# A change to a kernel

A Trainium2 kernel in Tile. Each change is traced through the code before it is run; then its result is given, and at the end why.

## The inputs

From the reference program:

~~~python
D_MODEL = 1024
BATCH = 1
SEQ = 2048
DEPTH = 1
DEC_BATCH = 1
DEC_SEQ = 512
PAST_LEN = 128
GRID_W = 64
D_MIX = D_MODEL
N_MIXERS = 4
GROUP_W = D_MIX // N_MIXERS
HEAD_DIM = 64
GROUP_HEADS = GROUP_W // HEAD_DIM
EPS = 1e-6
SGU_CHUNK = 128
DN_HEADS = GROUP_HEADS
DN_DK = HEAD_DIM
DN_DV = HEAD_DIM
DN_CHUNK = 64
CONV_K = 5
DN_CONV_CH = DN_HEADS * (2 * DN_DK + DN_DV)
ATT_HEADS = GROUP_HEADS
ATT_KV_HEADS = 2
ATT_QBLOCK = 128
ROPE_THETA = 10000.0
ROPE_AXIS_DIM = HEAD_DIM // 2
ROPE_FREQS = ROPE_AXIS_DIM // 2
POOL_WINDOWS = (2, 4, 8, 16)
POOL_GROUP = GROUP_W // len(POOL_WINDOWS)
IN_WIDTHS = (
    GROUP_W, GROUP_W, GROUP_W,
    DN_HEADS * DN_DK, DN_HEADS * DN_DK, DN_HEADS * DN_DV,
    DN_HEADS * DN_DV, 2 * DN_HEADS, 2 * DN_HEADS,
    ATT_HEADS * HEAD_DIM, ATT_KV_HEADS * HEAD_DIM,
    ATT_KV_HEADS * HEAD_DIM, ATT_HEADS * HEAD_DIM,
    GROUP_W, GROUP_W,
)
IN_COLS = sum(IN_WIDTHS)
kernel_name = "hybrid_parallel_group_encoder"
~~~

The reference program's inputs, by name, type and shape:

~~~text
x_prompt: float32 [1, 2048, 1024]
x_sample: float32 [1, 512, 1024]
norm_w: float32 [1, 1024]
w_in: float32 [1, 1024, 3088]
sgu_w: float32 [1, 4, 128, 128]
sgu_b: float32 [1, 4, 128]
conv_w: float32 [1, 5, 768]
a_log: float32 [1, 2, 4]
dt_bias: float32 [1, 2, 4]
dn_norm_w: float32 [1, 64]
q_norm_w: float32 [1, 64]
k_norm_w: float32 [1, 64]
pool_w: float32 [1, 4, 64, 64]
pool_scale: float32 [1, 256]
w_out: float32 [1, 1024, 1024]
~~~

## The kernel

This version passes the check below. Parts that the changes do not touch are left out, as marked.

~~~python
from contextlib import ExitStack
import concourse.bass as bass
import concourse.tile as tile
from concourse import mybir
from concourse._compat import with_exitstack
F32 = mybir.dt.float32
F16 = mybir.dt.float16
I32 = mybir.dt.int32
AF = mybir.ActivationFunctionType
ALU = mybir.AluOpType
AX = mybir.AxisListType
PSUM = bass.MemoryType.PSUM
DRAM = bass.MemoryType.DRAM
WS = 256.0
IWS = 1.0 / WS
MS = 1.0 / 16.0
EPS = 1e-6
KSC = 16.0
SSC = 8.0
DSC = 16.0
EARLY = 4
NAA = 5
LAG = 4
KBV = 1
E8 = 4
CVA = 0
REST = 28
PST = 1
LOWER = -2000000
NBB = 0
PAIR = ""
ZT = "tmp"
RT = "tmp"
MID = 3
URG = 4000000
# ... lines 36 to 42 stand in the diff
    def __init__(self, tc, NP, NS, ins, outs):
        self.tc, self.nc = tc, tc.nc
        self.I, self.O = ins, outs
        self.turn, self.pools = {}, []
        self.NP, self.NS = NP, NS
        self.T = NP + NS
        self.NB, self.NT = self.T // 512, self.T // 128
        self.seqs = [(0, NP), (NP, NS)]
        self.first = {s // 512 for s, n in self.seqs}
        self.last = {(s + n) // 512 - 1 for s, n in self.seqs}
    def rsqrt_pool(self, pool, y, x, shape, tag):
        G, V = self.nc.gpsimd, self.nc.vector
        t = pool.tile(shape, F32, tag=tag + "_t", name=tag + "_t", bufs=2)
        V.tensor_scalar(y.bitcast(I32), x.bitcast(I32), -0.5, MAGIC, op0=ALU.mult, op1=ALU.add)
        for _ in range(3):
            G.tensor_tensor(t, y, y, op=ALU.mult)
            G.tensor_tensor(t, t, x, op=ALU.mult)
            G.tensor_scalar(t, t, -0.5, 1.5, op0=ALU.mult, op1=ALU.add)
            G.tensor_tensor(y, t, y, op=ALU.mult)
    def rsqrt(self, pool, y, x, shape, tag):
        V = self.nc.vector
        t = pool.tile(shape, F32, tag=tag + "_t", name=tag + "_t", bufs=2)
        V.tensor_scalar(y.bitcast(I32), x.bitcast(I32), -0.5, MAGIC, op0=ALU.mult, op1=ALU.add)
        for _ in range(3):
            V.tensor_tensor(t, y, y, op=ALU.mult)
            V.scalar_tensor_tensor(t, t, -0.5, x, op0=ALU.mult, op1=ALU.mult)
            last = V.scalar_tensor_tensor(y, t, 1.5, y, op0=ALU.add, op1=ALU.mult)
        return last.ins
    def pool(self, ctx, name, bufs=1, side="left"):
        p = ctx.enter_context(self.tc.tile_pool(name=name, bufs=bufs, side=side, reuse_waits="tile"))
        self.pools.append((name, p))
        return p
    def split3(self, parts, x, V=None):
        V = V or self.nc.vector
        for i, p in enumerate(parts):
            V.tensor_copy(p, x)
            if i < 2:
                V.tensor_tensor(x, x, p, op=ALU.subtract)
    def bank(self, tag, shape, name):
        g = self.BANKS[tag]
        self.turn[tag] = self.turn.get(tag, -1) + 1
        return self.ps.tile(shape, F32, tag=g[self.turn[tag] % len(g)], name=name, bufs=1)
    def split_w(self, pool, src, cols, tag, stage=None):
        nc = self.nc
        t = pool.tile([128, 2, 8, cols], F16, tag=tag, name=tag)
        for c in range(0, cols, 128):
            n = min(128, cols - c)
            w = self.stage() if stage is None else stage
            nc.sync.dma_start(w[:, :, :n], src[:, c:c + n].rearrange("(k p) c -> p k c", p=128))
            self.split_w_sb(t[:, :, :, c:c + n], w[:, :, :n])
        return t
    def stage(self):
        return self.st.tile([128, 8, 128], F32, tag="wst", name="wst")
    def split_w_sb(self, t, w):
        nc = self.nc
        nc.scalar.activation(t[:, 0], w, AF.Copy, scale=WS)
        nc.vector.scalar_tensor_tensor(t[:, 1], w, WS, t[:, 0], op0=ALU.mult, op1=ALU.subtract)
    def mm_fm(self, ps, w, x):
        *_, last = self.mm_parts(ps, w, x)
        return last
    def mm_parts(self, ps, w, x):
        for k in range(8):
            for i, (a, b) in enumerate(((0, 0), (1, 0), (0, 1))):
# ... lines 106 to 108 left out
    def mm_fm2(self, ps, w, x, mid=None):
        for k in range(8):
            for p, v in zip(ps, w):
                for i, (a, b) in enumerate(((0, 0), (1, 0), (0, 1))):
# ... lines 113 to 116 left out
    def consts(self, ctx):
        tc, nc, I = self.tc, self.nc, self.I
# ... lines 119 to 123 left out
        NB, NT = self.NB, self.NT
# ... lines 125 to 130 left out
        self.XL = [d.tile([128, 1024], F32, name=f"xl{b}") for b in range(NB)]
        self.OD = [d.tile([128, 4, 256], F32, name=f"od{b}") for b in range(NB)]
        self.AT = [[d.tile([128, 2, 512], F16, name=f"at{t}_{i}") for i in range(2)] for t in range(NT)]
# ... lines 134 to 136 left out
        self.TT = [[d.tile([128, 2, 512], F16, name=f"tt{t}_{i}") for i in range(2)] for t in range(NT)]
# ... lines 138 to 151 left out
    def late_consts(self, p):
        nc, I, cp = self.nc, self.I, self.cp
# ... lines 154 to 159 left out
        for i, n in enumerate(("negf", "negb")):
            t = cp.tile([128, 128], F16, tag=n + "h", name=n)
            nc.gpsimd.dma_start(t, I[n])
            self.neg.append(t)
# ... lines 164 to 171 left out
    def phase1(self):
        tc, nc, I = self.tc, self.nc, self.I
        V, A, G, PE = nc.vector, nc.scalar, nc.gpsimd, nc.tensor
        NB = self.NB
        with ExitStack() as ctx:
            P = lambda n, b: self.pool(ctx, n, b, "right")
            xp, ho, sp, rp = P("x1", 5), P("h1o", 1), P("s1", 2), P("raw", 2)
            wp, he, ep, gp = P("w1", 1), P("h1e", 1), P("e1", 2), P("gt", 1)
            W, C = {}, {}
# ... lines 181 to 187 left out
            def sgu_consts():
                C["w"] = sgu = gp.tile([128, 4, 128], F32, name="sgu")
                nc.sync.dma_start(sgu, I["sguT"])
                C["b"] = sgb = gp.tile([128, 2, 128], F32, name="sgb")
# ... lines 192 to 202 left out
            def load_x(b):
                xt = []
                def load_xt(k):
# ... lines 206 to 211 left out
                    xt.append(xk)
                if b == 0:
                    r0 = rp.tile([128, 6, 516], F32, tag="raw", name="sq0")
                    x0 = rp.tile([128, 6, 516], F32, tag="raw", name="sq1")
                    sp_ = self.bank("D", [128, 4], "ss0")
# ... lines 217 to 234 left out
                else:
# ... lines 236 to 239 left out
                    ss = sums.pop(b)
# ... lines 241 to 243 left out
                rb = self.bank("D", [128, 512], "rb")
# ... lines 245 to 248 left out
                for k in range(8):
                    stt = V.scalar_tensor_tensor(xt[k], xt[k], self.nw[:, k:k + 1], rb,
                                                 op0=ALU.mult, op1=ALU.mult)
                    act = A.activation(xs[:, 0, k, :], xt[k], AF.Copy)
                    if k == 3:
                        C["stt"], C["act"] = stt.ins, act.ins
                    (V if b == 0 and k % 2 else G).tensor_tensor(xs[:, 1, k, :], xt[k], xs[:, 0, k, :], op=ALU.subtract)
                nc.sync.dma_start(self.XS[b], xs)
                return xs
            def conv(b):
                raw = raws[b]
                sq_ps = self.bank("C", [128, 4, 4], "ssps")
                vs, keys = [], []
                for ct in range(6):
                    cv = ep.tile([128, 512], F32, tag="cv", name="cv")
                    if CVA:
                        A.activation(cv, raw[:, ct, 0:512], AF.Copy, scale=self.convw[:, ct, 0:1])
# ... lines 266 to 270 left out
                    if ct < 4:
# ... lines 272 to 274 left out
                        if not s:
                            keys.append(dst)
                        hl = ep.tile([128, 2, 512], F16, tag="hl", name="hl")
                        A.activation(hl[:, 0], dst, AF.Copy, scale=KSC)
                        V.scalar_tensor_tensor(hl[:, 1], dst, KSC, hl[:, 0], op0=ALU.mult, op1=ALU.subtract)
                        for par in range(2):
                            rows = slice(par * 64, par * 64 + 64)
                            for p in range(3):
                                nc.sync.dma_start(self.KX[b][:, p, :, par * 2 + pair, s, :].rearrange("t d f -> d t f"),
                                                  hl[rows, p % 2].rearrange("d (t f) -> d t f", t=4))
# ... lines 285 to 291 left out
                    else:
                        v = ep.tile([128, 512], F32, tag=f"v{ct}", name="v", bufs=1)
                        C["silu"] = A.activation(v, cv, AF.Silu).ins
                        vs.append(v)
# ... lines 296 to 300 left out
                def turn(t2, parts):
                    tp = self.bank("B", [128, 2, 2, 2, 64], "tp")
                    for i in range(2):
                        for pr in range(2):
                            tt = 2 * t2 + i
                            PE.transpose(tp[:, i, pr].rearrange("p a d -> p (a d)"),
                                         parts[pr][:, tt * 128:(tt + 1) * 128], self.ident)
                    return tp
                for t2 in range(2):
                    tp = turn(t2, keys)
                    sq = ep.tile([128, 2, 4, 64], F32, tag="sq", name="sqk", bufs=1)
                    for i in range(2):
                        A.activation(heads(kv[:, 2 * t2 + i, 0]), turned(tp[:, i]), AF.Copy)
# ... lines 314 to 330 left out
            def qkv(b, xs):
                raw = rp.tile([128, 6, 516], F32, tag="raw", name="raw")
                raws[b] = raw
                for ct in range(6):
                    acc = self.bank("P", [128, 512], "acc")
                    self.mm_fm(acc, get_w(ct), xs)
                    A.activation(raw[:, ct, 2:514], acc, AF.Copy, scale=IWS)
# ... lines 338 to 346 left out
            def tmajor(b, xs):
# ... lines 348 to 352 left out
                for tt in range(4):
                    t = b * 4 + tt
                    acc = self.bank("P", [128, 512], "acct")
# ... lines 356 to 361 left out
                    A.activation(av[:, tt, :], acc[:, 0:256], AF.Copy, scale=IWS)
                    cv3 = acc[:, 256:384].rearrange("p (k d) -> p k d", k=2)
                    A.activation(vt[:, tt, :, 0:64], cv3, AF.Copy, scale=IWS)
                    V.scalar_tensor_tensor(vt[:, tt, :, 65:129], cv3, IWS, vt[:, tt, :, 0:64],
                                           op0=ALU.mult, op1=ALU.subtract)
                    A.activation(self.BA[:, t, :], acc[:, 384:400], AF.Copy, scale=IWS)
# ... lines 368 to 374 left out
                C["r4"] = self.rsqrt(ep, r4, s4, [128, 16], "r4")
# ... lines 376 to 378 left out
            def sgu_mix(b, av):
                for ft in range(2):
                    mx = self.bank("D", [128, 4, 128], "mx")
                    for tt in range(4):
                        for hh in range(2):
                            h = 2 * ft + hh
                            PE.matmul(mx[hh * 64:(hh + 1) * 64, tt, :], av[:, tt, h * 64:(h + 1) * 64],
                                      C["w"][:, h, :], start=True, stop=True)
                    t1 = ep.tile([128, 4, 128], F32, tag="sq", name="t1", bufs=1)
                    V.tensor_tensor(t1, mx, C["b"][:, ft:ft + 1, :].to_broadcast([128, 4, 128]), op=ALU.add)
# ... lines 389 to 396 left out
            with tc.issue_after(C["stt"]), tc.issue_after(C["act"]):
# ... lines 398 to 414 left out
            with tc.issue_after(C["silu"]), tc.issue_after(C["r4"]):
                self.gates(gp)
    def gates(self, p):
        tc, nc, I = self.tc, self.nc, self.I
        V, A, G, PE = nc.vector, nc.scalar, nc.gpsimd, nc.tensor
        n, ts = self.NT, slice(0, self.NT)
# ... lines 421 to 431 left out
        V.tensor_scalar(b, b, 1.0, None, op0=ALU.add)
# ... lines 433 to 435 left out
        V.tensor_tensor(xa, al, bc(dt), op=ALU.add)
        V.scalar_tensor_tensor(e, xa, -1.0, xa, op0=ALU.mult, op1=ALU.min)
        A.activation(e, e, AF.Exp)
        V.tensor_scalar(u, e, 1.0, None, op0=ALU.add)
        A.activation(l, u, AF.Ln)
        V.scalar_tensor_tensor(u, u, -1.0, e, op0=ALU.add, op1=ALU.subtract)
        V.tensor_tensor(l, l, u, op=ALU.subtract)
        V.scalar_tensor_tensor(l, xa, 0.0, l, op0=ALU.max, op1=ALU.add)
# ... lines 444 to 447 left out
        V.tensor_tensor(rk2, rk, rk, op=ALU.mult)
# ... lines 449 to 454 left out
        with tc.issue_after(ln):
            for i in range(2):
                lam = lams[:, :, i * 4:i * 4 + 4]
                for m, dst in ((self.mg[i], self.EG[i]), (self.lg[i], self.KDS[i])):
                    q = self.bank("D", [128, n, 4], "gq")
                    PE.matmul(q, m, g[:, :, i * 4:i * 4 + 4], start=True, stop=True)
                    A.activation(dst[:, ts], q, AF.Exp)
                q = self.bank("D", [128, n, 4], "gc")
                PE.matmul(q, self.mc[i], g[:, :, i * 4:i * 4 + 4], start=True, stop=True)
                V.tensor_tensor(lcj[:, :, i * 4:i * 4 + 4], lcj[:, :, i * 4:i * 4 + 4], q, op=ALU.subtract)
# ... lines 465 to 470 left out
            q = self.bank("D", [128, n, 8], "gtot")
            PE.matmul(q.rearrange("p t c -> p (t c)"), self.ones, g.rearrange("p t c -> p (t c)"), start=True, stop=True)
            A.activation(self.EGT[:, ts], q, AF.Exp)
    SRC = ("bz0", "bz1", "QA", "QB", "C", "D", "cz0", "cz1", "dz0", "dz1", "au0", "au1", "az0", "az1")
    def fold(self):
        nc, I, G, PE, A = self.nc, self.I, self.nc.gpsimd, self.nc.tensor, self.nc.scalar
# ... lines 477 to 480 left out
        for g in range(4):
            r = slice((g % 2) * 64, (g % 2) * 64 + 64)
            nc.sync.dma_start(bd[r, g // 2, r], I["pool_w"][g])
        self.bd = bd
    def weights(self, *names):
        nc, I, PE, A = self.nc, self.I, self.nc.tensor, self.nc.scalar
# ... lines 487 to 491 left out
        fold = {"C": (0, slice(0, 64), slice(64, 128)), "D": (0, slice(64, 128), slice(64, 128)),
                "E": (1, slice(0, 128), slice(0, 128))}
        for n in names:
# ... lines 495 to 497 left out
            if n in fold:
# ... lines 499 to 502 left out
                for kh in range(2):
                    fp = self.bank("F", [128, 4, 128], "foldp")
# ... lines 505 to 507 left out
                    A.activation(w[:, kh * 4:kh * 4 + 4, cd], fp[:, :, 0:m], AF.Copy)
# ... lines 509 to 512 left out
    def phase2(self, names, ep, shared, stop=None):
        tc, nc, I = self.tc, self.nc, self.I
        V, A, G, PE = nc.vector, nc.scalar, nc.gpsimd, nc.tensor
        NB, W = self.NB, self.W2
        if "qw" not in vars(self):
# ... lines 518 to 528 left out
            for h in (4, 2):
                self.rexp.append(wp.tile([3 * h, 128], F16, name=f"rexp{h}"))
# ... lines 531 to 543 left out
        def gate(n, xs, dst, tags, acc=None):
            if acc is None:
                acc = self.bank(tags, [128, 512], "accz")
# ... lines 547 to 549 left out
        def norm_sums(sq, h):
            sb = self.bank("NA", [128, 512], "ssp")
# ... lines 552 to 561 left out
        def norm_turn(r16, h):
            sb = self.bank("NA", [128, 512], "turned")
# ... lines 564 to 567 left out
            A.activation(rt[0:3 * h], sb[0:3 * h, :], AF.Copy)
            return rt
        def norm_spread(rt, h):
            rb = self.bank("NA", [128, 512], "rb")
            PE.matmul(rb, rexp[0 if h == 4 else 1], rt[0:3 * h], start=True, stop=True)
            return rb
        def pool_block(b, f):
            x = pools[f].pop(b)
            lo, hi, every = slice(0, 64), slice(64, 128), slice(0, 128)
# ... lines 577 to 588 left out
            for r, y in ((lo, sg), (hi, sh)):
# ... lines 590 to 593 left out
                V.scalar_tensor_tensor(sg[r, 8:520], y[r, 8:520], pinv[r, f:f + 1], x[r, 8:520],
                                       op0=ALU.mult, op1=ALU.subtract)
# ... lines 596 to 620 left out
        def rope_q(a, c, cs):
# ... lines 622 to 626 left out
            V.tensor_tensor(a, a, t[1], op=ALU.subtract)
            V.tensor_tensor(c, c, t[0], op=ALU.add)
        def finish_q(b, q, rt):
# ... lines 630 to 634 left out
            for i in range(2):
                A.activation(s[:, 0, i], q[i], AF.Copy)
                V.tensor_tensor(s[:, 1, i], q[i], s[:, 0, i], op=ALU.subtract)
# ... lines 638 to 642 left out
        def finish_k(b, kt, rt):
# ... lines 644 to 647 left out
            A.activation(s[:, 0, 0], kt, AF.Copy)
            G.tensor_tensor(s[:, 1, 0], kt, s[:, 0, 0], op=ALU.subtract)
            store_qk(self.KS[b], s)
        def later(ins):
            if late:
                with tc.issue_after(ins):
                    late.pop(0)()
        urgent = lambda: tc.high_priority(offset=URG)
        late = self.late
        def load_xs(b):
            xs = []
            for k in range(8):
                x = self.xp.tile([128, 2, 512], F16, tag="xs2", name="xs2", bufs=8)
                nc.sync.dma_start(x, self.XS[b][:, :, k, :])
                xs.append(x)
            return xs
        def gates(b, xs=None):
            tags = tags_of(b)
            xs = xs or load_xs(b)
            for n in names:
# ... lines 668 to 679 left out
                if n[0] == "a":
                    acc = self.bank(tags, [128, 512], "accu")
# ... lines 682 to 692 left out
        def chain(sq, h, finish):
            st = {}
            def first():
                with urgent():
                    st["r"] = norm_sums(sq, h)
            def turn():
                with urgent():
                    st["r"] = norm_turn(st["r"], h)
            late.extend([first, turn, lambda: finish(st["r"])])
        for b in range(NB if stop is None else stop):
# ... lines 703 to 708 left out
            lo, hi = slice(0, 64), slice(64, 128)
            def col(n):
                acc = self.bank(tags, [128, 512], "accq")
                return acc, self.mm_fm(acc, W[n], xs)
            if "QA" in names or "C" in names:
# ... lines 714 to 716 left out
            if "QA" in names:
                q = [ep.tile([128, 512], F32, tag=f"q{i}", name="q", bufs=1) for i in range(2)]
                sqs = []
                for i, n in enumerate(("QA", "QB")):
                    acc, mm = col(n)
                    sqs.append(tmp512("sq"))
                    A.activation(sqs[i], acc, AF.Square, scale=IWS)
                    A.activation(q[i], acc, AF.Copy, scale=qw[:, i:i + 1])
# ... lines 725 to 728 left out
            if "E" in names:
                acc, mm = col("E")
                raw = new_raw(b, 1)
                A.activation(raw[:, 8:520], acc, AF.Copy, scale=IWS)
                later(mm)
                pool_ready(b, 1)
            if "C" in names:
                kt, ks = [ep.tile([128, 512], F32, tag=f"k{i}", name="k", bufs=1) for i in range(2)]
                raw = new_raw(b, 0)
                ac, ad = (self.bank(tags, [128, 512], "accq") for _ in range(2))
                mm = self.mm_fm2((ac, ad), (W["C"], W["D"]), xs, later)
                A.activation(kt[lo], ac[lo], AF.Copy, scale=IWS)
                A.activation(ks[hi], ac[lo], AF.Copy, scale=IWS)
                A.activation(raw[lo, 8:520], ac[hi], AF.Copy, scale=IWS)
                A.activation(kt[hi], ad[lo], AF.Copy, scale=IWS)
                A.activation(ks[lo], ad[lo], AF.Copy, scale=IWS)
                A.activation(raw[hi, 8:520], ad[hi], AF.Copy, scale=IWS)
# ... lines 746 to 753 left out
        while late and names is not PASS[0]:
            late.pop(0)()
        return gates
    def phase3(self, kp, ap, wp, ep, e5, rest, post):
        tc, nc, I = self.tc, self.nc, self.I
        V, A, G, PE, NB = nc.vector, nc.scalar, nc.gpsimd, nc.tensor, self.NB
        if True:
            wo = []
            for k in range(8):
# ... lines 763 to 765 left out
                A.activation(t[:, 0], w, AF.Copy, scale=WS)
                V.scalar_tensor_tensor(t[:, 1], w, WS, t[:, 0], op0=ALU.mult, op1=ALU.subtract)
                wo.append(t)
# ... lines 769 to 777 left out
            def row_max(seq, b, h):
# ... lines 779 to 783 left out
                for qt in range(4):
                    for sc in range(nsc):
                        mp = self.bank("M" + w0(b), [128, 512], "mp")
# ... lines 787 to 792 left out
                mr = self.bank("M" + w0(b), [128, 512], "mr")
                for qt in range(4):
                    PE.matmul(mr[64:65, qt * 128:qt * 128 + 128], m16[:, qt:qt + 1], self.id16,
                              start=True, stop=True, tile_position=(0, 64))
                A.activation(qb[64:65, :], mr[64:65, :], AF.Copy)
            qs, ocs = {}, {}
            def attn(seq, b, h, nxt):
# ... lines 800 to 804 left out
                qa, qb = qs.pop((b, h))
                O = self.bank("O", [128, 4, 65], "O")
                for st in range(nst):
                    c = slice(st * 128, st * 128 + 128)
                    sp = self.bank("S" + w0(b), [128, 512], "sp")
# ... lines 810 to 815 left out
                    A.activation(p[:, 0], e, AF.Copy)
                    (G if st % E8 == 1 else V).tensor_tensor(p[:, 1], e, p[:, 0], op=ALU.subtract)
                    v = vt[:, st // 4, st % 4, kv]
                    for qt in range(4):
                        q = slice(qt * 128, qt * 128 + 128)
                        for i, (w, a, z) in enumerate(((0, 0, 65), (0, 65, 129), (1, 0, 65))):
                            mm = PE.matmul(O[:, qt, 0:z - a], p[:, w, q], v[:, a:z], start=st == 0 and qt == 0 and i == 0,
                                           stop=st == nst - 1 and i == 2, skip_group_check=True)
# ... lines 824 to 831 left out
                for f in range(2):
                    sz = ap.tile([128, 512], F32, tag="sz3", name="sz3", bufs=1)
                    nc.sync.dma_start(sz, self.SZ[b][2 + f])
                    tp = self.bank("M" + w0(b), [128, 512], "tp3")
# ... lines 836 to 840 left out
            def outproj(b):
                mix = []
                for f in range(8):
# ... lines 844 to 846 left out
                    mix.append(m)
                def units():
                    for tt in range(4):
# ... lines 850 to 853 left out
                        for n in range(2):
                            op = self.bank("X" + str(max(0, b - NB + 3)), [128, 512], "op")
                            for i, k in enumerate((0, 1, 6, 7, 2, 3, 4, 5)):
                                for j, (a, c) in enumerate(((0, 0), (0, 1), (1, 0))):
# ... lines 858 to 868 left out
                queue.append((clock[0] + LAG, units()))
            queue, clock, p5 = [(REST, rest)], [0], []
            def pool5():
                if not p5:
                    p5.append(e5())
                return p5[0]
            def pump(ins):
                clock[0] += 1
                n = 1
                with tc.high_priority(offset=LOWER), tc.issue_after(ins):
                    while n and queue and queue[0][0] <= clock[0]:
                        if next(queue[0][1], 0) == 0:
                            queue.pop(0)
                        else:
                            n -= 1
            def load_kv(s0, n):
# ... lines 885 to 888 left out
                for kv in range(2):
# ... lines 890 to 892 left out
                    for b in range(n // 512):
                        kd = self.KS[s0 // 512 + b]
                        c = slice(b * 512, b * 512 + 512)
# ... lines 896 to 898 left out
                    KA.append(ka)
                    KB.append(kb)
# ... lines 901 to 909 left out
            for i, w in enumerate(work):
# ... lines 911 to 919 left out
    def run(self):
        tc = self.tc
        self.ropeng = tc.nc.gpsimd
        with ExitStack() as ctx:
            self.consts(ctx)
            self.st = self.pool(ctx, "wst", 2, "right")
# ... lines 926 to 955 left out
    def front(self, dp, dq):
        nc = self.nc
        V, A, G, PE = nc.vector, nc.scalar, nc.gpsimd, nc.tensor
        TTs = [dp.tile([128, 8, 128], F32, name=f"tt{d}") for d in range(2)]
        Tns = [dp.tile([128, 8, 64], F32, name=f"tn{d}") for d in range(2)]
        for x in TTs + Tns:
            G.memset(x, 0.0)
        done, st = [], {}
        def pre(t):
            grp = "B" if done else "B0"
            kx, ky = [dq.tile([128, 4, 2, 128], F16, tag=f"kx{i}", name="kx", bufs=2) for i in range(2)]
            for i, x in enumerate((kx, ky)):
                nc.sync.dma_start(x.rearrange("p h s f -> p (h s f)"),
                                  self.KX[t // 4][t % 4, i:i + 2].rearrange("p d h s f -> (p d) (h s f)"))
            if t % 4 == 0:
                ctp = self.bank(grp, [128, 512], "ctp")
# ... lines 972 to 974 left out
                st["ct"] = dq.tile([24, 512], F16, tag="ct", name="ct", bufs=1)
                A.activation(st["ct"], ctp[0:24, :], AF.Copy)
            ct = st["ct"][:, t % 4 * 128:t % 4 * 128 + 128]
            dts, nls = [], []
            for d in range(2):
                gp = self.bank(grp, [128, 4, 128], "gp")
# ... lines 981 to 985 left out
                              start=False, stop=True, skip_group_check=True)
                for u in range(4):
                    A.activation(dt[:, u, :], gp[:, u, :], AF.Exp, bias=self.LCJ[:, t, d * 4 + u:d * 4 + u + 1])
                dts.append(dt)
            for d in range(2):
                nls.append(dp.tile([128, 4, 128], F32, tag="nl", name="nl", bufs=8 + 2 * EARLY))
            for par in range(2):
                kk = self.bank(grp, [128, 2, 2, 128], "kk")
                for pr in range(2):
                    for x in (kx, ky):
                        PE.matmul(kk[:, pr].rearrange("p s f -> p (s f)"), kx[:, par * 2 + pr, 0, :],
                                  x[:, par * 2 + pr].rearrange("p s f -> p (s f)"), start=x is kx, stop=x is ky)
                us = slice(par * 2, par * 2 + 2)
                for d in range(2):
                    V.scalar_tensor_tensor(nls[d][:, us, :], kk[:, :, 0, :], -1.0 / KSC ** 2, dts[d][:, us, :],
                                           op0=ALU.mult, op1=ALU.mult)
                    V.scalar_tensor_tensor(dts[d][:, us, :], kk[:, :, 1, :], 1.0 / KSC ** 2, dts[d][:, us, :],
                                           op0=ALU.mult, op1=ALU.mult)
            for d in range(2):
                nl = nls[d]
                dg = dq.tile([128, 4, 32], F32, tag="dg", name="dg", bufs=2)
                for B in range(4):
                    r = slice(B * 32, B * 32 + 32)
                    if d == 0:
                        V.transpose(dg[r], nl[r, :, r])
                    else:
                        A.activation(dg[r], nl[r, :, r], AF.Copy)
                l0 = (t % 4 * 2 + d) * 16
                nc.sync.dma_start(self.DG[t // 4][l0:l0 + 16].rearrange("(u b) (r c) -> (b r) u c", u=4, r=32), dg)
                at = dq.tile([128, 2, 512], F16, tag="at16", name="at16", bufs=2)
                A.activation(at[:, 0], dts[d].rearrange("p u f -> p (u f)"), AF.Copy)
                G.tensor_tensor(at[:, 1], dts[d].rearrange("p u f -> p (u f)"), at[:, 0], op=ALU.subtract)
                nc.sync.dma_start(self.AT[t][d], at)
                st[t, d] = nl
        def lanes(tds):
            L = len(tds) * 16
            b = tds[0][0] // 4
            done.append(b)
            nf = dp.tile([128, 1056], F32, tag="lnl", name="lnl", bufs=1)
            xf = dp.tile([128, 1056], F32, tag="lx", name="lx", bufs=1)
            sq = lambda t: t[:, 0:1024].rearrange("p (a b) -> p a b", b=32)
            halves = lambda t: t.rearrange("p (h x) -> p h x", x=528)[:, :, 0:512].rearrange(
                "p h (a b) -> p h a b", b=32)[:, :, :, 0:16]
            nl, xt, nh, xh = sq(nf), sq(xf), halves(nf), halves(xf)
            nc.sync.dma_start(nf[:, 0:1024], self.DG[b])
            G.memset(xf, 0.0)
            G.memset(xf[:, 0:1024:33], 1.0)
            def dot(out, x, y, shape):
                tmp = dp.tile([128, 1024], F32, tag="ltmp", name="ltmp", bufs=1)
                n = shape[1] * shape[2] * shape[3]
                t = tmp[:, 0:n].rearrange("p (a b c) -> p a b c", a=shape[1], b=shape[2])
                V.tensor_tensor(t, x.to_broadcast(shape), y.to_broadcast(shape), op=ALU.mult)
                V.tensor_reduce(out, t, axis=AX.X, op=ALU.add)
            for i in range(1, 16):
                dot(xh[:, :, 0:i, i], xh[:, :, 0:i, 0:i], nh[:, :, i:i + 1, 0:i], [128, 2, i, i])
            z = xt[:, 0:16, 16:32]
            for k in range(0, 16, 4):
                dot(z[:, k:k + 4, :], nl[:, 16:32, k:16].unsqueeze(1), xt[:, k:k + 4, k:16].unsqueeze(2), [128, 4, 16, 16 - k])
            for k in range(12, -4, -4):
# ... lines 1045 to 1117 stand in the diff
        V, A, G, PE = nc.vector, nc.scalar, nc.gpsimd, nc.tensor
        S = {}
        done = {}
        def rec(t, d, seq):
            b, tt = t // 4, t % 4
            kx = dp.tile([128, 4, 2, 128], F16, tag="kx3", name="kx3", bufs=2)
            nc.sync.dma_start(kx.rearrange("p h s f -> p (h s f)"),
                              self.KX[b][tt, 0:2].rearrange("p d h s f -> (p d) (h s f)"))
            kv = dp.tile([128, 2, 4, 64], F32, tag="kv2", name="kv2", bufs=2)
            nc.sync.dma_start(kv.rearrange("p s h d -> p (s h d)"), self.KV[b][tt])
            at, TT = [dp.tile([128, 2, 4, 128], F16, tag=n, name=n, bufs=2) for n in ("at2", "tt2")]
            nc.sync.dma_start(at.rearrange("p i u f -> p i (u f)"), self.AT[t][d])
            nc.sync.dma_start(TT.rearrange("p i u f -> p i (u f)"), self.TT[t][d])
            kds = self.KDS[d][:, t, :].unsqueeze(2)
            k16 = dp.tile([128, 2, 4, 2, 64], F16, tag="kd16", name="kd16", bufs=2)
            G.tensor_tensor(k16[:, 0], kv[:, 0].unsqueeze(2).to_broadcast([128, 4, 2, 64]),
                            kds.unsqueeze(3).to_broadcast([128, 4, 2, 64]), op=ALU.mult)
            G.tensor_tensor(kv[:, 0], kv[:, 0], kds.to_broadcast([128, 4, 64]), op=ALU.mult)
            G.tensor_tensor(k16[:, 1], kv[:, 0].unsqueeze(2).to_broadcast([128, 4, 2, 64]), k16[:, 0], op=ALU.subtract)
            s = S.get((seq, d))
            up = self.bank("D", [128, 512], "up")
            ks = up.rearrange("p (q h d) -> p q h d", q=2, h=4)
            o = dp.tile([128, 4, 64], F32, tag="o", name="o", bufs=3)
            PAIRS = ((0, 0), (0, 1), (1, 0))
            each = lambda x: x.unsqueeze(2).to_broadcast([128, 4, 64])
            if s is None:
                S[seq, d] = dp.tile([128, 4, 64], F32, tag=f"S{seq}{d}", name="S", bufs=1)
            if s is not None:
                s16 = dp.tile([128, 2, 4, 64], F16, tag=f"s16{d}", name="s16", bufs=1)
                A.activation(s16[:, 0], s, AF.Copy, scale=SSC)
                V.scalar_tensor_tensor(s16[:, 1], s, SSC, s16[:, 0], op0=ALU.mult, op1=ALU.subtract)
                for q in range(2):
                    for h in range(4):
                        for i in range(2):
                            PE.matmul(ks[:, q, h, :], kx[:, h, q, :], s16[:, i, h, :], start=i == 0, stop=i == 1)
                V.tensor_tensor(o, ks[:, 0], each(self.NEG[d][:, t, :]), op=ALU.mult)
                V.tensor_tensor(kv[:, 1], o, kv[:, 1], op=ALU.add)
                V.tensor_tensor(o, ks[:, 1], each(self.EG[d][:, t, :]), op=ALU.mult)
                G.tensor_tensor(s, s, each(self.EGT[:, t, d * 4:d * 4 + 4]), op=ALU.mult)
            r = kv[:, 1]
            r16, v16 = [dp.tile([128, 2, 4, 64], F16, tag=n, name=n, bufs=2) for n in ("r16", "v16")]
            A.activation(r16[:, 0], r, AF.Copy, scale=DSC)
            V.scalar_tensor_tensor(r16[:, 1], r, DSC, r16[:, 0], op0=ALU.mult, op1=ALU.subtract)
            av, su = ks[:, 0], ks[:, 1]
            for h in range(4):
                for n, (a, c) in enumerate(PAIRS):
                    PE.matmul(av[:, h, :], TT[:, a, h, :], r16[:, c, h, :], start=n == 0, stop=n == 2)
            A.activation(v16[:, 0], av, AF.Copy)
            V.tensor_tensor(v16[:, 1], av, v16[:, 0], op=ALU.subtract)
            for h in range(4):
                for n, (a, c) in enumerate(PAIRS):
                    PE.matmul(su[:, h, :], k16[:, a, h].rearrange("p i d -> p (i d)"), v16[:, c, h, :], start=n == 0, stop=n == 2)
            if s is not None:
                V.scalar_tensor_tensor(s, su, 1.0 / DSC ** 2, s, op0=ALU.mult, op1=ALU.add)
            else:
                V.tensor_scalar(S[seq, d], su, 1.0 / DSC ** 2, None, op0=ALU.mult)
            for h in range(4):
                for n, (a, c) in enumerate(PAIRS):
                    PE.matmul(av[:, h, :], at[:, a, h, :], v16[:, c, h, :], start=n == 0, stop=n == 2)
# ... lines 1177 to 1180 left out
            second = t in done
            if second:
                ol = dp.tile([128, 4, 64], F32, tag="ol", name="ol", bufs=1)
                nc.sync.dma_start(ol.rearrange("p h d -> p (h d)"), self.OD[b][:, tt, :])
            if second:
                G.tensor_tensor(o, o, ol, op=ALU.add)
            nc.sync.dma_start(self.OD[b][:, tt, :], o.rearrange("p h d -> p (h d)"))
            done[t] = 2 if second else 1
        def post(dp, b):
            ob = dp.tile([128, 4, 4, 64], F32, tag="ob", name="ob", bufs=1)
            nc.sync.dma_start(ob.rearrange("p t h d -> p t (h d)"), self.OD[b])
            m = dp.tile([128, 4, 4], F32, tag="om", name="om", bufs=2)
            for i in range(2):
                sq = dp.tile([128, 8, 64], F32, tag="szb", name="osq", bufs=1)
                A.activation(sq.rearrange("p a d -> p (a d)"), ob[:, 2 * i:2 * i + 2].rearrange("p t h d -> p (t h d)"), AF.Square)
                V.tensor_reduce(m[:, 2 * i:2 * i + 2, :].rearrange("p t h -> p (t h)"), sq, axis=AX.X, op=ALU.add)
            rq = self.RQK[:, b * 4:b * 4 + 4, 4:8]
            V.tensor_tensor(m, m, rq, op=ALU.mult)
            V.tensor_tensor(m, m, rq, op=ALU.mult)
            V.tensor_scalar(m, m, 1.0 / 64.0, EPS, op0=ALU.mult, op1=ALU.add)
            s = dp.tile([128, 4, 4], F32, tag="os", name="os", bufs=2)
            self.rsqrt(dp, s, m, [128, 4, 4], "os")
            V.tensor_tensor(s, s, rq, op=ALU.mult)
            ob3 = ob.rearrange("p t h d -> p (t h) d")
            G.tensor_tensor(ob3, ob3, s.rearrange("p t h -> p (t h)").unsqueeze(2).to_broadcast([128, 16, 64]), op=ALU.mult)
            for f in range(2):
                sz = dp.tile([128, 512], F32, tag="szb", name="szb", bufs=1)
                nc.sync.dma_start(sz, self.SZ[b][f])
                tp = self.bank("M0" if b == 0 else "M2" if b == self.NB - 1 else "M", [128, 512], "tpo")
                for tt in range(4):
                    PE.transpose(tp[:, tt * 128:tt * 128 + 128],
                                 ob[:, tt, 2 * f:2 * f + 2, :].rearrange("p h d -> p (h d)"), self.ident)
                V.scalar_tensor_tensor(sz, tp, self.dnw, sz, op0=ALU.mult, op1=ALU.mult)
                self.store_mix(dp, b, 2 + f, sz, 2.0 ** -9)
        return rec, post
    def deltanet(self, fp, rp):
        tc = self.tc
        pre, lanes, levels = self.front(*fp)
        step, post = self.recurrence(rp)
        order, recs = [], []
        for q, (s0, n) in enumerate(self.seqs):
            k, b0 = n // 512, s0 // 512
            lo, hi = 0, k - 1
            while lo <= hi:
                order.append(b0 + lo)
                if hi != lo:
                    order.append(b0 + hi)
                lo, hi = lo + 1, hi - 1
            f = [(4 * b0 + i, 0, q) for i in range(4 * k)]
            r = [(4 * b0 + i, 1, q) for i in range(4 * k - 1, -1, -1)]
            recs += [f, r]
        ready = set()
        for t in range(4):
            pre(4 * order[0] + t)
        for i, b in enumerate(order):
            tds = [(4 * b + t, d) for t in range(4) for d in range(2)]
            lanes(tds)
            nxt = list(range(4 * order[i + 1], 4 * order[i + 1] + 4)) if i + 1 < len(order) else []
# ... lines 1239 to 1246 stand in the diff
                if len(go) <= (i == len(order) - 2):
                    break
                for r in sorted(go, key=lambda r: -len(r))[:2] if i == len(order) - 1 else go:
                    step(*r.pop(0))
        return post
    def store_mix(self, pool, b, f, y, scale, shared=False):
        nc = self.nc
        if shared:
            m = pool.tile([128, 2, 2, 512], F16, tag="qk16", name="mixs", bufs=1)[:, 0]
        else:
            m = pool.tile([128, 2, 512], F16, tag="mixs", name="mixs", bufs=1)
        nc.scalar.activation(m[:, 0], y, AF.Copy, scale=scale * MS)
        nc.vector.scalar_tensor_tensor(m[:, 1], y, scale * MS, m[:, 0], op0=ALU.mult, op1=ALU.subtract)
        nc.sync.dma_start(self.MIX[b][f], m)
def host_arrays(np, inp):
    g = {k: np.asarray(v) for k, v in inp.items()}
    xp, xs = g["x_prompt"][0], g["x_sample"][0]
    NP, NS = xp.shape[0], xs.shape[0]
    x = np.concatenate([xp, xs], 0)
    w = g["w_in"][0]
    names = ["au", "av", "az", "bq", "bk", "bv", "bz", "bb", "ba", "cq", "ck", "cv", "cz", "dx", "dz"]
    widths = [256, 256, 256, 256, 256, 256, 256, 8, 8, 256, 128, 128, 256, 256, 256]
    W, o = {}, 0
    for n, wd in zip(names, widths):
        W[n] = w[:, o:o + wd]
        o += wd
    ph = np.concatenate([np.arange(64) + 64 * h for h in (0, 2, 1, 3)])
    out = {"x": x, "xT": x.T, "norm_w": g["norm_w"][0]}
    out["wg1"] = np.concatenate([W["bq"][:, ph], W["bk"][:, ph], W["bv"][:, ph]], 1)
    out["wtm"] = np.concatenate([W["av"], W["cv"], W["bb"], W["ba"]], 1)
    cw = g["conv_w"][0]
    cw = np.concatenate([cw[:, i * 256:(i + 1) * 256][:, ph] for i in range(3)], 1)
    out["convw"] = cw.T.reshape(6, 128, 5).transpose(1, 0, 2)
    out["sguT"] = g["sgu_w"][0].transpose(2, 0, 1)
    out["sgu_b"] = g["sgu_b"][0]
    out["ident"] = np.eye(128, dtype=np.float32)
    o2 = np.zeros((128, 2), np.float32)
    o2[:64, 0] = 1
    o2[64:, 1] = 1
    out["ones2"] = o2
    l, i = np.arange(128)[:, None], np.arange(128)[None, :]
    f4 = np.float32
    out["mgf"], out["mgb"] = (l <= i).astype(f4), (l >= i).astype(f4)
    out["mcf"], out["mcb"] = out["mgf"] - (l <= 63).astype(f4), out["mgb"] - (l >= 64).astype(f4)
    out["lgf"], out["lgb"] = (l > i).astype(f4), (l < i).astype(f4)
    out["negf"], out["negb"] = -60000.0 * (l > i).astype(f4), -60000.0 * (l < i).astype(f4)
    out["dt_bias"], out["a_log"] = g["dt_bias"][0].reshape(8), g["a_log"][0].reshape(8)
    out["dn_norm_w"] = g["dn_norm_w"][0]
    qx = lambda part: np.concatenate([h * 64 + a * 32 + part * 16 + np.arange(16) for h in range(4) for a in range(2)])
    cat = [W["bz"], W["cq"][:, qx(0)], W["cq"][:, qx(1)], W["ck"][:, qx(0)[:64]], W["ck"][:, qx(1)[:64]], W["cz"], W["dz"], W["au"], W["az"]]
    out["wg2"] = np.concatenate(cat, 1)
    out["wdxT"] = W["dx"].T
    out["pool_w"], out["pool_scale"] = g["pool_w"][0], g["pool_scale"][0]
    qn, kn = g["q_norm_w"][0], g["k_norm_w"][0]
    wcol = lambda v, part: v[qx(part) % 64]
    k0, k1 = (wcol(kn, i)[:64] for i in range(2))
    out["qkw"] = np.stack([wcol(qn, 0), wcol(qn, 1), np.concatenate([k0, k1]), np.concatenate([k1, k0])], 1)
    win = np.repeat(np.array([2, 4, 8, 16]), 64).reshape(2, 128)
# ... lines 1305 to 1340 left out
~~~

## The check

Each version is built for the chip and then run in the instruction-level simulator with its race detector on. The run must end, and the outputs must be finite and agree with the reference within bounds. A version can fail by a data race, a semaphore race, a deadlock, NaN or inf, wrong values, a read of memory that it has not written, or a refusal by the build. The simulator fills memory that was never written with NaN and refuses most reads of bytes that still belong to an earlier tile. Tile gives a tile its slot at its first write; tiles of one tag take their slots in the order in which the code first writes them, while other ready work may be reordered; a deadlock over slots is found when the kernel is built.

## Change 1, to the kernel above

~~~diff
--- before.py
+++ after.py
@@ -36,7 +36,7 @@
 MAGIC = float(0x5F3759DF)
 PASS = (("C", "D", "E", "cz1", "cz0"), ("QA", "QB", "az0", "au0", "bz1"), ("dz1", "dz0", "bz0", "az1", "au1"))
 class Trunk:
-    BANKS = dict(A=("a0", "a1"), B=("b0", "b1"), C=("c",), D=("d0", "d1"), E=("e",),
+    BANKS = dict(A=("a0", "a1"), B=("b0", "b1"), C=("c",), CE=("c", "e"), D=("d0", "d1"), E=("e",),
                  S=("a0", "a1", "b1"), O=("b0",), M=("c", "d1", "d0"), X=("e",), P=("a0", "a1", "e"),
                  AA=("a0", "a1", "d0"), F=("a0", "a1"), NA=("a0", "a1"), B0=("b0", "b1", "c", "e"), S0=("a0", "a1"), M0=("c", "b1"), X0=("e",),
                  M2=("c", "d1"), X1=("e", "d0"), X2=("e", "d0", "a0", "a1", "b1", "c"), S2=("a0", "a1", "b1"))
@@ -1045,73 +1045,82 @@
                 w = xt[:, 16:20 + k, 16 + k:20 + k].rearrange("p b a -> p a b")
                 dot(z[:, :, k:k + 4], w.unsqueeze(1), z[:, :, 0:k + 4].unsqueeze(2), [128, 16, 4, k + 4])
             nc.sync.dma_start(self.XL[b], xf[:, 0:1024])
-        def levels(t, d):
-            nls = [st.pop((t + j, d)) for j in range(2)]
-            TT, Tn = TTs[d], Tns[d]
-            at = lambda j, rows, cols: nls[j // 4][rows, j % 4, cols]
-            d32 = dp.tile([128, 8, 32], F32, tag=f"d32{d}", name="d32", bufs=1)
-            for j in range(2):
-                l0 = ((t + j) % 4 * 2 + d) * 16
-                nc.sync.dma_start(d32[:, j * 4:j * 4 + 4], self.XL[t // 4][l0:l0 + 16].rearrange(
-                    "(u b) (c r) -> (b c) u r", u=4, c=32))
-            if d == 0:
-                tnd = dp.tile([128, 8, 32], F32, tag="tnd", name="tnd", bufs=1)
-                V.transpose(tnd.rearrange("p u r -> p (u r)"), d32.rearrange("p u r -> p (u r)"))
-                for B in range(4):
+        def levels(t):
+            nls = [[st.pop((t + j, d)) for j in range(2)] for d in range(2)]
+            at = lambda d, j, rows, cols: nls[d][j // 4][rows, j % 4, cols]
+            both = range(2)
+            tnds = []
+            for d in both:
+                TT, Tn = TTs[d], Tns[d]
+                d32 = dp.tile([128, 8, 32], F32, tag=f"d32{d}", name="d32", bufs=1)
+                for j in range(2):
+                    l0 = ((t + j) % 4 * 2 + d) * 16
+                    nc.sync.dma_start(d32[:, j * 4:j * 4 + 4], self.XL[t // 4][l0:l0 + 16].rearrange(
+                        "(u b) (c r) -> (b c) u r", u=4, c=32))
+                if d == 0:
+                    tnd = dp.tile([128, 8, 32], F32, tag="tnd", name="tnd", bufs=1)
+                    V.transpose(tnd.rearrange("p u r -> p (u r)"), d32.rearrange("p u r -> p (u r)"))
+                    for B in range(4):
+                        r = slice(B * 32, B * 32 + 32)
+                        A.activation(TT[r, :, r], d32[r], AF.Copy)
+                else:
+                    tnd = d32
+                    for B in range(4):
+                        r = slice(B * 32, B * 32 + 32)
+                        V.transpose(TT[r, :, r], d32[r])
+                for j in range(2):
+                    B = 2 * d + j
                     r = slice(B * 32, B * 32 + 32)
-                    A.activation(TT[r, :, r], d32[r], AF.Copy)
-            else:
-                tnd = d32
-                for B in range(4):
-                    r = slice(B * 32, B * 32 + 32)
-                    V.transpose(TT[r, :, r], d32[r])
-            P = d
-            for j in range(2):
-                B = 2 * P + j
-                r = slice(B * 32, B * 32 + 32)
-                A.activation(Tn[r, :, j * 32:j * 32 + 32], tnd[r], AF.Copy)
-            z1p = self.bank("CE"[d], [128, 8, 32], "z1p")
-            z1 = dp.tile([128, 8, 64], F32, tag=f"z{d}", name="z1", bufs=1)[:, :, 0:32]
-            hs = []
+                    A.activation(Tn[r, :, j * 32:j * 32 + 32], tnd[r], AF.Copy)
+                tnds.append(tnd)
+            halves = []
             for H in range(2):
-                p, s = (2 * H, 2 * H + 1) if d == 0 else (2 * H + 1, 2 * H)
-                pr, sr = slice(p * 32, p * 32 + 32), slice(s * 32, s * 32 + 32)
-                hs.append((pr, sr))
-                for u in range(8):
-                    PE.matmul(z1p[sr, u, :], at(u, pr, sr), tnd[pr, u, :], start=True, stop=True,
+                for d in both:
+                    p, s = (2 * H, 2 * H + 1) if d == 0 else (2 * H + 1, 2 * H)
+                    halves.append((d, H, slice(p * 32, p * 32 + 32), slice(s * 32, s * 32 + 32)))
+            z1p = self.bank("CE", [128, 8, 32], "z1p")
+            z1 = dp.tile([128, 8, 64], F32, tag="z", name="z1", bufs=2)[:, :, 0:32]
+            for u in range(8):
+                for d, H, pr, sr in halves:
+                    PE.matmul(z1p[sr, u, :], at(d, u, pr, sr), tnds[d][pr, u, :], start=True, stop=True,
                               tile_position=(pr.start, sr.start))
-                A.activation(z1[sr], z1p[sr], AF.Copy)
-            t1p = self.bank("CE"[d], [128, 2, 8, 32], "t1p")
-            for H, (pr, sr) in enumerate(hs):
-                for u in range(8):
-                    PE.matmul(t1p[pr, 0, u, :], z1[sr, u, :], TT[sr, u, sr], start=True, stop=True,
+            A.activation(z1, z1p, AF.Copy)
+            t1p = self.bank("CE", [128, 2, 8, 32], "t1p")
+            for u in range(8):
+                for d, H, pr, sr in halves:
+                    PE.matmul(t1p[pr, 0, u, :], z1[sr, u, :], TTs[d][sr, u, sr], start=True, stop=True,
                               tile_position=(sr.start, pr.start))
-                if H == P:
-                    for u in range(8):
-                        PE.matmul(t1p[sr, 1, u, :], TT[sr, u, sr], z1[sr, u, :], start=True, stop=True,
+                for d, H, pr, sr in halves:
+                    if H == d:
+                        PE.matmul(t1p[sr, 1, u, :], TTs[d][sr, u, sr], z1[sr, u, :], start=True, stop=True,
                                   tile_position=(sr.start, sr.start))
-            for H, (pr, sr) in enumerate(hs):
-                A.activation(TT[pr, :, sr], t1p[pr, 0], AF.Copy)
-                if H == P:
-                    c0 = pr.start - P * 64
-                    A.activation(Tn[sr, :, c0:c0 + 32], t1p[sr, 1], AF.Copy)
-            Pr, Sr = slice(P * 64, P * 64 + 64), slice(64 - P * 64, 128 - P * 64)
-            z2p = self.bank("CE"[d], [128, 8, 64], "z2p")
-            z2 = dp.tile([128, 8, 64], F32, tag=f"z{d}", name="z2", bufs=1)
+            for d, H, pr, sr in halves:
+                if H == d:
+                    c0 = pr.start - d * 64
+                    A.activation(Tns[d][sr, :, c0:c0 + 32], t1p[sr, 1], AF.Copy)
+            for d, H, pr, sr in halves:
+                A.activation(TTs[d][pr, :, sr], t1p[pr, 0], AF.Copy)
+            ends = [(d, slice(d * 64, d * 64 + 64), slice(64 - d * 64, 128 - d * 64)) for d in both]
+            z2p = self.bank("CE", [128, 8, 64], "z2p")
+            z2 = dp.tile([128, 8, 64], F32, tag="z", name="z2", bufs=2)
             for u in range(8):
-                PE.matmul(z2p[Sr, u, :], at(u, Pr, Sr), Tn[Pr, u, :], start=True, stop=True,
-                          tile_position=(Pr.start, Sr.start))
-            A.activation(z2[Sr], z2p[Sr], AF.Copy)
-            t2p = self.bank("CE"[d], [128, 8, 64], "t2p")
+                for d, Pr, Sr in ends:
+                    PE.matmul(z2p[Sr, u, :], at(d, u, Pr, Sr), Tns[d][Pr, u, :], start=True, stop=True,
+                              tile_position=(Pr.start, Sr.start))
+            A.activation(z2, z2p, AF.Copy)
+            t2p = self.bank("CE", [128, 8, 64], "t2p")
             for u in range(8):
-                PE.matmul(t2p[Pr, u, :], z2[Sr, u, :], TT[Sr, u, Sr], start=True, stop=True,
-                          tile_position=(Sr.start, Pr.start))
-            A.activation(TT[Pr, :, Sr], t2p[Pr], AF.Copy)
-            t16 = dp.tile([128, 2, 8, 128], F16, tag="tt16", name="tt16", bufs=1)
-            A.activation(t16[:, 0], TT, AF.Copy)
-            (G if d else V).tensor_tensor(t16[:, 1], TT, t16[:, 0], op=ALU.subtract)
-            for j in range(2):
-                nc.sync.dma_start(self.TT[t + j][d], t16[:, :, j * 4:j * 4 + 4].rearrange("p i u f -> p i (u f)"))
+                for d, Pr, Sr in ends:
+                    PE.matmul(t2p[Pr, u, :], z2[Sr, u, :], TTs[d][Sr, u, Sr], start=True, stop=True,
+                              tile_position=(Sr.start, Pr.start))
+            for d, Pr, Sr in ends:
+                TT = TTs[d]
+                A.activation(TT[Pr, :, Sr], t2p[Pr], AF.Copy)
+                t16 = dp.tile([128, 2, 8, 128], F16, tag="tt16", name="tt16", bufs=1)
+                A.activation(t16[:, 0], TT, AF.Copy)
+                (G if d else V).tensor_tensor(t16[:, 1], TT, t16[:, 0], op=ALU.subtract)
+                for j in range(2):
+                    nc.sync.dma_start(self.TT[t + j][d], t16[:, :, j * 4:j * 4 + 4].rearrange("p i u f -> p i (u f)"))
         return pre, lanes, levels
     def recurrence(self, dp):
         nc = self.nc
@@ -1239,8 +1248,7 @@
             for t, m in ((0, EARLY), (2, 4)):
                 while nxt and len(nxt) > 4 - m:
                     pre(nxt.pop(0))
-                for d in range(2):
-                    levels(4 * b + t, d)
+                levels(4 * b + t)
             ready.add(b)
             while True:
                 go = [r for r in recs if r and r[0][0] // 4 in ready]
~~~

### Trace

1. Hunks in order.
- Hunk 1: adds bank group `CE=("c", "e")` to `BANKS`.
- Hunk 2: `levels(t, d)` becomes `levels(t)`. Both directions run in one call. `z1p`, `t1p`, `z2p`, `t2p` come from `self.bank("CE", ...)` and are each shared by d = 0 and d = 1. Tags `z0`/`z1` (bufs=1) become one tag `z` (bufs=2). `z1` and `z2` are copied over all 128 partitions. Matmul loops are now `u` outermost. Tags `d320`, `d321`, `tnd`, `tt16` are unchanged.
- Hunk 3: the caller makes one `levels(4 * b + t)` call in place of two.

2. Bank rotation. `self.turn["CE"]` goes 0, 1, 2, 3 in the first call: `z1p` on tag c, `t1p` on e, `z2p` on c, `t2p` on e. Four calls per `levels` keep the parity, so a middle call and the last call give the same map. Bytes per partition: `z1p` 8·32·4 = 1024, `t1p` 2·8·32·4 = 2048, `z2p` and `t2p` 2048. Each fits one bank, and no new PSUM tag appears.

3. Slot cycle? `z2p` needs c free: the last reader of `z1p` is `A.activation(z1, z1p, AF.Copy)`, which precedes it. `t2p` needs e: the readers of `t1p` are the `Tns` and `TTs` copies, which depend only on the `t1p` matmuls and on earlier work. Tag `z` holds `z1` then `z2` in two slots; the next `z1` needs only the `t1p` matmuls of the earlier call. The second `tt16` waits on two DMAs of the first, which depend on nothing later. The `nl` count: both versions issue `pre` before the levels of a pair; for t = 0, 8 live plus `2 * EARLY` = 8 new gives 16 = `bufs=8 + 2 * EARLY`, and a call now holds four at once, all already written. No cycle forms. SBUF for `z` is 2 × 2048 bytes as before.

4. The `halves` list, in quadrants (32 partitions each):
- (d0, H0): pr = q0, sr = q1
- (d1, H0): pr = q1, sr = q0
- (d0, H1): pr = q2, sr = q3
- (d1, H1): pr = q3, sr = q2

5. Is every new full read covered? `z1p[sr, u, :]` covers q1, q0, q3, q2 for u = 0..7, so `A.activation(z1, z1p, ...)` reads 128 partitions all written in this tile. `ends` gives (d0: Pr 0:64, Sr 64:128) and (d1: Pr 64:128, Sr 0:64); `z2p[Sr, u, :]` covers both halves, so the full `z2` copy is covered as well. `t1p[pr, 0]` is written on all four quadrants. `t1p[sr, 1]` is written and read only where `H == d`: q1 for d0, q2 for d1. No unwritten byte is read.

6. Do the directions overwrite each other? In `z1p` d0 owns q1, q3 and d1 owns q0, q2. In `t1p[:, 0]` d0 owns q0, q2 and d1 owns q1, q3. In `z2p` and `t2p` the halves are disjoint. `z1[sr]` as read by each direction is the quadrant that direction wrote. `c0 = pr.start - d * 64` is 0 for d0 and 96 − 64 = 32 for d1, as with the old `P = d`. `B = 2 * d + j` matches `2 * P + j`. The values are those of the old code.

7. Written-bits. Every matmul has `start=True, stop=True`, so each overwrites its own output and nothing accumulates. A later start clears bits and leaves data, so this closes whatever the order.

8. Row tiles and banks. The Trainium skill, "PSUM — Partial Sum Buffer", quotes the vendor that different row tiles must not access one bank at the same time and that software has to synchronise them; its measured collision is for two row tiles writing one bank × quadrant. Two TensorE instructions get only queue order from Tile, which does not cover row tiles. So each bank × quadrant is listed with the row tile (`tile_position[0]`) that writes it.
- `z1p`: q1 ← row 0, q0 ← row 32, q3 ← row 64, q2 ← row 96. One row tile per quadrant.
- `z2p`: q2, q3 ← row 0; q0, q1 ← row 64. One per quadrant.
- `t2p`: q0, q1 ← row 64; q2, q3 ← row 0. One per quadrant.
- `t1p[pr, 0]`, position `(sr.start, pr.start)`: q0 ← row 32, q1 ← row 0, q2 ← row 96, q3 ← row 64.
- `t1p[sr, 1]`, position `(sr.start, sr.start)`: d0 writes q1 ← row 32; d1 writes q2 ← row 64.

9. Does `t1p` now put two row tiles on one quadrant? Both halves of `t1p` lie in the single bank e (columns 0–255 and 256–511). Quadrant q1 gets row 0 from d1 (`t1p[q1, 0, u]`) and row 32 from d0 (`t1p[q1, 1, u]`). Quadrant q2 gets row 96 from d0 and row 64 from d1. For u = 0 the issue order is (32→q0), (0→q1), (96→q2), (64→q3), (32→q1), (64→q2). The second and fifth share q1, the third and sixth share q2. The same pairs recur for u = 4 and u = 7, and across trips, where (32→q1) of one `u` is followed three matmuls later by (0→q1) of the next.

10. Does the old code contradict this? There each direction had its own bank. For d0: row 32 → q0 and q1, row 96 → q2. For d1: row 0 → q1, row 64 → q3 and q2. Several row tiles shared a bank, but each quadrant of `t1p` that was written had exactly one. The pairing in step 9 is therefore new with this change.

11. What orders those pairs? They write disjoint bytes and neither reads the other's output, so there is no data dependency. Their inputs (`z1`, the diagonal blocks `TTs[d][sr, u, sr]`) are all ready before the first `t1p` matmul, since `z1` is now one copy. The Trainium skill, "TensorE: Matmul & The Clock Gate", states that matmuls start and end in program order, but that those on different row groups run concurrently, a few nanoseconds apart. Program order thus does not keep the two writes apart in time. Each writes 32 fp32 columns, above the 4 columns at which the collision error was measured. No wait stands between them in the printed lines.

12. Remaining places. The ScalarE reads of `t1p` follow all its matmuls, and engine pairs on one bank are serialised by Tile. The `TTs[d][pr, :, sr]` writes touch off-diagonal blocks, after the reads. `V.transpose` has one input and its operands are as before. The DMAs to `self.TT[t + j][d]` keep their indices. Removing the `for d` loop of the caller removes no explicit wait.

13. Weighing. Space, slots, coverage and values close in steps 2 to 7. The open fault is step 9: unsynchronised TensorE writes from row tiles 0 and 32 into q1, and from 96 and 64 into q2, of bank e, met in the first `levels` call on every schedule. Whether the builder refuses this pattern before the run is not shown. The forecast is a PSUM bank conflict reported as a data race; a refusal at build is the second possibility.

Verdict before the run: it fails with a data race (chance of passing: 17 in 100).

### Result

The version failed with a data race.

~~~text
PsumBankConflict: PSUM bank conflict (core 0): PE WRITE(t1p_5163) and the earlier PE WRITE(t1p_5163) both use PSUM bank 4, partitions 32-63, and nothing orders them: the earlier instruction is PE instruction #3645 and engine PE is only synchronized with PE instructions through #3627. PSUM collision: two Tensor Engine matmuls from different row tiles (stationary operands at SBUF partitions 0 and 32, tiling mode 32x32) write the same PSUM bank quadrant (partitions 32-63 and 32-63) without ordering. The PE array runs different row tiles of one tiling mode concurrently; on trn2 this is NRT error 1004 (PSUM_COLLISION) at 4 or more fp32 columns per matmul and silently wrong sums at 1-2 columns.
Prior Instruction I-5165 :  PE Matmult wait:S[DVE_49]>=691 out=[dt.float32@t1p_5163_set+16384:[[512, 32], [1, 32]]] in=[dt.float32@tt1_4484_set:[[1024, 32], [1, 32]], dt.float32@z1_5129_set:[[512, 32], [1, 32]]] start_tensor_calc=True stop_tensor_calc=True tile_size=(32, 32) tile_position=(0, 32) 
Current Instruction I-5168 :  PE Matmult out=[dt.float32@t1p_5163_set+16640:[[512, 32], [1, 32]]] in=[dt.float32@z1_5129_set+16384:[[512, 32], [1, 32]], dt.float32@tt0_4483_set+32800:[[1024, 32], [1, 32]]] start_tensor_calc=True stop_tensor_calc=True tile_size=(32, 32) tile_position=(32, 32) 
~~~

## Trying a fix

Step 9 found this fault: I-5165 is (0→q1), `t1p[pr, 0]` of d1, and I-5168 is (32→q1), `t1p[sr, 1]` of d0, both in PSUM bank 4, partitions 32-63. The second family needs another bank or a wait; q2 repeats the slip.

~~~diff
--- before.py
+++ after.py
@@ -1079,11 +1079,11 @@
                     p, s = (2 * H, 2 * H + 1) if d == 0 else (2 * H + 1, 2 * H)
                     halves.append((d, H, slice(p * 32, p * 32 + 32), slice(s * 32, s * 32 + 32)))
-            z1p = self.bank("CE", [128, 8, 32], "z1p")
+            z1p = self.bank("CE", [128, 2, 8, 32], "z1p")
             z1 = dp.tile([128, 8, 64], F32, tag="z", name="z1", bufs=2)[:, :, 0:32]
             for u in range(8):
                 for d, H, pr, sr in halves:
-                    PE.matmul(z1p[sr, u, :], at(d, u, pr, sr), tnds[d][pr, u, :], start=True, stop=True,
+                    PE.matmul(z1p[sr, 0, u, :], at(d, u, pr, sr), tnds[d][pr, u, :], start=True, stop=True,
                               tile_position=(pr.start, sr.start))
-            A.activation(z1, z1p, AF.Copy)
+            A.activation(z1, z1p[:, 0], AF.Copy)
             t1p = self.bank("CE", [128, 2, 8, 32], "t1p")
             for u in range(8):
@@ -1093,10 +1093,10 @@
                 for d, H, pr, sr in halves:
                     if H == d:
-                        PE.matmul(t1p[sr, 1, u, :], TTs[d][sr, u, sr], z1[sr, u, :], start=True, stop=True,
+                        PE.matmul(z1p[sr, 1, u, :], TTs[d][sr, u, sr], z1[sr, u, :], start=True, stop=True,
                                   tile_position=(sr.start, sr.start))
             for d, H, pr, sr in halves:
                 if H == d:
                     c0 = pr.start - d * 64
-                    A.activation(Tns[d][sr, :, c0:c0 + 32], t1p[sr, 1], AF.Copy)
+                    A.activation(Tns[d][sr, :, c0:c0 + 32], z1p[sr, 1], AF.Copy)
             for d, H, pr, sr in halves:
                 A.activation(TTs[d][pr, :, sr], t1p[pr, 0], AF.Copy)
~~~

Each quadrant of `t1p` keeps one row tile. In the bank of `z1p`, q1 and q2 get a second row tile, but those matmuls read `z1`, whose copy waits for every earlier `z1p` matmul. `z1p` now fills exactly 2048 bytes, and the four turns stay. It is held until the `Tns` copies, which `z2p` needs anyway, so no slot cycle forms. A later fault in other work on tags c and e remains the main risk. Chance of passing: 84 in 100.

The patched version passed the check.

The pass confirms that bank 4 no longer takes an unordered pair, and that holding `z1p` until the `Tns` copies makes no slot cycle; the patched version was not run on a chip. The patch cures the fault: in `z1p` the second row tile's matmuls read `z1`, so they wait for its copy. It gives up an earlier release of `z1p` and leaves half of `t1p` unused. No other printed `levels` tile needs mending.

## Why change 1 failed

The rule that decides is in the message and in the Trainium skill, "PSUM — Partial Sum Buffer": two row tiles of one tiling mode may not write one bank × quadrant unordered. The vendor sentence quoted there speaks of the whole bank; the message and the measured case are per quadrant.

Before the change each direction had its own bank, so every quadrant written in its `t1p` had one row tile.

A run on the chip is exposed to the same fault: 32 columns exceeds the 4 at which error 1004 was measured (not run here).

The trace in hindsight. Steps 8 and 9 decided it, with the list of row tiles per quadrant. One reason in step 11 is false: that all inputs of the `t1p` matmuls are ready before the first of them "since `z1` is now one copy". The `z1p` matmuls of d = 1 read `tnds[1]`, which is `d32`, so `z1` does not wait for `V.transpose(TT[r, :, r], d32[r])`. The second `t1p` matmul reads that block of `tt1` and carries `wait:S[DVE_49]>=691`. The verdict does not rest on this, since that wait stands before the first matmul of the pair and not between the two.

The result settles the doubt of step 13: the build does not refuse the pattern. The second pair, rows 96 and 64 on partitions 64-95, was not reported. In the patched version `t1p` keeps row 96 there, and row 64 writes `z1p[sr, 1]`, behind the copy into `z1`.

Step 8 stated Tile's queue-only ordering without a line of code; the later matmul of the pair, printed with no wait, bears it out.

To carry over. When a change merges matmuls with `tile_position` from separate PSUM banks into one tile, list for each 32-partition quadrant of the bank the row tiles that write it. Two different row tiles of one tiling mode on one quadrant, with nothing to order them, collide even at disjoint columns.
